# A change to a kernel

A Trainium2 kernel in raw Bass. Each change is traced through the code before it is run; then its result is given, and at the end why.

## The inputs

From the reference program:

~~~python
D_MODEL = 1024
BATCH = 1
SEQ = 1024
DEPTH = 1
GRID_W = 64
CTX_LEN = 256
HEAD_DIM = 64
A_HEADS = 8
A_KV_HEADS = 2
A_WINDOW = 128
A_BLOCK = 128
B_HEADS = 8
NA_MAX_KH = 8
NA_KW = 16
NA_ROW_BLOCK = 2
A_WIDTH = A_HEADS * HEAD_DIM
A_KV_WIDTH = A_KV_HEADS * HEAD_DIM
B_WIDTH = B_HEADS * HEAD_DIM
MIX_WIDTH = A_WIDTH + B_WIDTH
IN_COLS = A_WIDTH + 2 * A_KV_WIDTH + 3 * B_WIDTH
FFN_HIDDEN = -(-8 * D_MODEL // (3 * 256)) * 256
N_MOD = 6
ROPE_BASE = 10000.0
EPS = 1e-6
CHUNK = 64
D_MIX = D_MODEL
D_A = D_MIX // 2
D_B = D_MIX - D_A
A_HEADS_2 = 4
A_HEAD_DIM = D_A // A_HEADS_2
B_HEADS_2 = 4
B_DK = D_B // 2
B_DV = D_B
B_HEAD_K = B_DK // B_HEADS_2
B_HEAD_V = B_DV // B_HEADS_2
B_GATE_RANK = 16
B_GATE_TAU = 16.0
D_FF = 4 * D_MODEL
D_IN = 2 * D_A + 2 * B_DK + 2 * B_DV + B_GATE_RANK
_drawn_inputs = setup_inputs
def setup_inputs(seed=0):
    out = dict(first_inputs(seed))
    for name, value in second_inputs(seed + 1).items():
        if name != "x":
            out[name + "_2"] = value
    return out
def setup_inputs(seed=0):
    import zlib
    import numpy as np
    out = dict(_drawn_inputs(seed))
    spreads = {}
    factors = {'norm1_g': 4.218,
     'qn_a': 8.0,
     'kn_a': 8.0,
     'sink_a': 8.0,
     'qn_b': 8.0,
     'kn_b': 8.0,
     'rpb_b': 8.0,
     'on_a': 3.521,
     'on_b': 3.519,
     'norm2_g': 2.826,
     'gmlp_ln_g_2': 19.262,
     'gmlp_ln_b_2': 45.446,
     'gla_out_g_2': 10.122,
     'gmlp_bs_2': 8.0,
     'gmlp_out_g_2': 6.361,
     'post_mix_g_2': 2.957,
     'pre_ff_g_2': 2.773,
     'post_ff_g_2': 3.1}
    for name, (base, spread) in spreads.items():
        noise = np.random.default_rng([zlib.crc32(name.encode()), seed]).standard_normal(out[name].shape)
        drawn = base * np.exp(spread * noise) if base else spread * noise
        out[name] = __import__('jax').numpy.asarray(drawn.astype(out[name].dtype))
    for name, factor in factors.items():
        out[name] = (out[name] * factor).astype(out[name].dtype)
    return out
~~~

## The kernel

This version passes the check below. Parts that the changes do not touch are left out, as marked.

~~~python
from contextlib import ExitStack
import numpy as np
import concourse.bass as bass
from concourse import mybir
F32 = mybir.dt.float32
F32R = mybir.dt.float32r
ALU = mybir.AluOpType
ACT = mybir.ActivationFunctionType
AX_X = mybir.AxisListType.X
ds = bass.ds
P = 128
D = 1024
S = 1024
CTX = 256
NT = S // P
NC = CTX // P
KT = D // P
HD = 64
A_KV = 128
# ... lines 20 to 22 left out
PN = 256
# ... lines 24 to 35 left out
def bcast(ap, axis, n):
    shape = list(ap.shape)
    return ap.unsqueeze(axis).broadcast_to(shape[:axis] + [n] + shape[axis:])
def program(nc, t, out):
    BASE, TOP = 16512, 229344
    place = [BASE]
    def at(name, shape, dt, offset):
        return nc.alloc_sbuf_tensor_at(name, [P] + shape, dt, offset=offset)
# ... lines 44 to 47 left out
        return offset
    def fixed(name, shape, dt=F32):
        n = 4
        for x in shape:
            n *= x
        return at(name, shape, dt, region(n))
    ident = fixed("ident", [P])
    pick_at = place[0]
    pick_x = fixed("pick_x", [P])
    pick_c = fixed("pick_c", [P])
    head_gain_at = place[0]
    head_gain = fixed("head_gain", [4, HD])
    neg_sink = fixed("neg_sink", [8])
    row_mask = fixed("row_mask", [NI])
    col_mask = fixed("col_mask", [GRID])
    neg_half = fixed("neg_half", [40])
    cond = fixed("cond", [2, KT])
    sumsq = fixed("sumsq", [16])
    msq = fixed("msq", [16])
    rstd = fixed("rstd", [16])
    junk = at("junk", [D], mybir.dt.bfloat16, region(2 * D))
    hsum = fixed("hsum", [10, 4])
    hms = fixed("hms", [10, 4])
    hrs = fixed("hrs", [10, 4])
# ... lines 72 to 83 left out
    ht_hi = at("ht_hi", [KT, S], F32R, ht)
    ht_lo = at("ht_lo", [KT, S], F32R, ht + 32768)
    mod_w = at("mod_w", [8, 2048], F32, ht)
    xn = at("xn", [2, D], F32, xnr)
    rot = at("rot", [4, PN], F32, xnr)
    hsq_at = place[0]
    hsq = fixed("hsq", [2, PN])
    mod_q = at("mod_q", [PN], F32, xnr + 6144)
    mod_row = at("mod_row", [PN], F32, xnr + 7168)
    mod_part = at("mod_part", [2, PN], F32, xnr)
    q_nat = at("q_nat", [NT, D], F32, nat)
    k_off = nat + NT * D * 4
# ... lines 96 to 105 stand in the diff
    probs, masked = probs_s[:, :, 8:], masked_s[:, :, 8:]
    prob_t = [at("prob_t0", [2, 7 * P], F32, ring + 13440), at("prob_t1", [2, 7 * P], F32, xnr)]
    edge = at("edge", [2, NE, GRID], F32, ring + 20608)
    inner = at("inner", [2, CTX + NI * GRID], F32, ring + 27776)
    o_t = at("o_t", [P], F32, ring + 34432)
# ... lines 111 to 125 left out
    rpb_pad = nc.dram_tensor("rpb_pad", [RPAD + 8 * RPH + RPAD], F32, kind="Internal").ap()
    RPL = RPAD + 8 * RPH + RPAD
    rpb_skew = nc.dram_tensor("rpb_skew", [GRID * (RPL + 1)], F32, kind="Internal").ap()
    mod_dram = nc.dram_tensor("mod_dram", [4, D], F32, kind="Internal").ap()
    ctx = ExitStack()
    with ctx:
        ps = ctx.enter_context(nc.psum_tensor("ps", [P, 8, 512], F32))
        def sem(name):
            return ctx.enter_context(nc.semaphore(name))
        early_sems = []
        def early(name):
# ... lines 137 to 143 stand in the diff
        cond_in, pe_consts_in = early("cond_in"), early("pe_consts_in")
# ... lines 145 to 154 stand in the diff
        modb_in, neg_done = early("modb_in"), early("neg_done")
        hn_done, hg_done, roped = early("hn_done"), early("hg_done"), early("roped")
        skewed, pad_done, bias_in = early("skewed"), early("pad_done"), early("bias_in")
        mod2_landed, modx_part, modx_q, modx_row, modx_b, modx_out, modx_stored = (
            early(x) for x in ("mod2_landed", "modx_part", "modx_q", "modx_row", "modx_b", "modx_out", "modx_stored"))
        kt_tr, kt_hi, kt_lo = early("kt_tr"), early("kt_hi"), early("kt_lo")
        band_in = early("band_in")
        out_landed, quarter_hi = early("out_landed"), early("quarter_hi")
        on_in = early("on_in")
# ... lines 164 to 170 left out
        T_C, T_X, T_O, T_Z, T_M = 0, 2, 10, 18, 26
        def panel_of(w, col):
            return w[0].rearrange("(k p) n -> p k n", p=P)[:, :, col:col + PN] if isinstance(col, int) else \
                w[0].rearrange("(k p) n -> p k n", p=P)[:, :, ds(col, PN)]
        def stage_up():
            return stage[:, :].rearrange("p (k n) -> p k n", k=KT)
        CTX_COLS = [512, 1280, 1536, 1792, 2048]
        done = ExitStack()
        block = done.enter_context(nc.Block())
        def load_weights(sp, p, source, dst=None):
            if isinstance(p, int) and p in SECOND:
                if p > 1:
                    sp.wait_ge(w_lo_done, p - 1)
                sp.dma_start(stage_2[:, :].rearrange("p (k n) -> p k n", k=KT), source).then_inc(w_landed_2, 16)
                return
            if isinstance(p, int) and p - 1 in SECOND:
                sp.wait_ge(w_lo_done, p - 1)
            elif not isinstance(p, int) or p > 0:
                sp.wait_ge(w_lo_done, p)
            sp.dma_start(stage_up() if dst is None else dst, source).then_inc(w_landed, 16)
# ... lines 191 to 202 left out
        def sync_x(sp):
            for p in range(8):
                for m in (2 * p, 2 * p + 1):
# ... lines 206 to 213 left out
                    sp.dma_start(mod_b[0:1, :], t["b_mod"][0:1, 2 * D + m * PN:2 * D + (m + 1) * PN]).then_inc(modb_in, 16)
                if p < 7:
                    sp.wait_ge(modx_part, 2 * p + 2)
                    sp.dma_start(stage_up(), panel_of(t["w_in"], (p + 2) * PN)).then_inc(w_landed, 16)
            sp.wait_ge(modx_row, 16)
            sp.dma_start(mod_flat(15), mod_row[0:1, :]).then_inc(modx_stored, 16)
        def norm_tile(pool, j, before, width, groups=1):
            cols = slice(groups * j, groups * j + groups)
            pool.wait_ge(ss_done, before + j + 1)
            if before + j == 0:
                pool.wait_ge(ready, 1)
            pool.tensor_scalar(msq[:, cols], sumsq[:, cols], 1.0 / width, EPS, ALU.mult, ALU.add).then_inc(ms_done, 1)
            pool.wait_ge(ms_done, before + j + 1)
            if before:
                pool.wait_ge(xn_done, before)
            pool.tensor_tensor(rstd[:, cols], msq[:, cols], neg_half[:, cols], ALU.pow).then_inc(rs_done, 1)
        def sum_tile(act, j, before, source):
            if before + j:
                act.wait_ge(ss_done, before + j)
# ... lines 233 to 247 stand in the diff
            pe.wait_ge(xn_done, before + j + 1)
            if before:
                pe.wait_ge(tl_done, before + j - 1)
            for k in range(KT):
                mm = pe.transpose(ps[:, bank0 + step * b + k // 4, (k % 4) * P:(k % 4 + 1) * P],
                                  xn[:, b, k * P:(k + 1) * P], ident[:, :])
            mm.then_inc(tr_done, 1)
        def tile_cols(x, j):
            return x[:, :, j * P:(j + 1) * P] if isinstance(j, int) else x[:, :, ds(j * P, P)]
        def turned_hi(act, j, b, before, bank0=4, at=0, step=2):
            act.wait_ge(tr_done, before + 1)
            act.wait_ge(tr_done, before + j + 1)
            act.activation(tile_cols(ht_hi, j + at), turned(b, bank0, step), ACT.Copy).then_inc(th_done, 1)
# ... lines 261 to 295 stand in the diff
            if p < P_O:
                return dense_done, D_X + NT * (p - P_X + 1)
            return dense_done, D_O + NT * (p - P_O + 1)
        def split_hi(act, p, slot, used=None):
            act.wait_ge(*weights_landed(p))
            if used is None and p >= 2:
                used = panel_used(p - 2)
            if used is not None:
                act.wait_ge(*used)
            act.activation(w_hi[:, slot, :], staged(p)[:, :], ACT.Copy).then_inc(w_hi_done, 1)
        def split_lo(dve, p, slot):
            dve.wait_ge(w_hi_done, p + 1)
            dve.tensor_tensor(w_lo[:, slot, :], staged(p)[:, :], w_hi[:, slot, :].bitcast(F32), ALU.subtract).then_inc(w_lo_done, 1)
        def rows_pe(pe, p, slot, tiles, tiles_before, d0, lag=4, at=0, bank_of=None, weights=None):
            pe.wait_ge(w_lo_done, p + 1)
            views = [w[:, :] for w in weights] if weights else [w[:, slot, :] for w in (w_hi, w_lo)]
            wh, wl = (w.rearrange("p (k n) -> p k n", k=KT) for w in views)
            for j in range(tiles):
                pe.wait_ge(tl_done, tiles_before + j + 1)
                if not isinstance(d0, int) or d0 + j >= lag:
                    pe.wait_ge(dense_evac, d0 + j + 1 - lag)
                bank = (bank_of or bank_of_row)(j)
                for k in range(KT):
                    a, b = (x[:, k, (at + j) * P:(at + j + 1) * P] for x in (ht_hi, ht_lo))
                    pe.matmul(bank, a, wh[:, k, :], start=(k == 0), stop=False)
                    pe.matmul(bank, a, wl[:, k, :], start=False, stop=False)
                    mm = pe.matmul(bank, b, wh[:, k, :], start=False, stop=(k == KT - 1))
                mm.then_inc(dense_done, 1)
                yield j
# ... lines 325 to 328 left out
        X_PANELS = [("q", 0, PN, 0, True), ("q", PN, PN, 0, True), ("k", 0, A_KV, 1, True),
                    ("q", AW, PN, 2, False), ("q", AW + PN, PN, 2, False),
                    ("k", A_KV, PN, 3, False), ("k", A_KV + PN, PN, 3, False),
                    ("v", A_KV, PN, None, False), ("v", A_KV + PN, PN, None, False)]
        C_PANELS = [("k", 0, A_KV, 1, False), ("k", A_KV, PN, 3, False), ("k", A_KV + PN, PN, 3, False),
                    ("v", A_KV, PN, None, False), ("v", A_KV + PN, PN, None, False)]
        D_X = NC * len(C_PANELS)
        D_O = D_X + NT * len(X_PANELS)
        def each_tile(eng, tiles):
            if tiles < 4:
                for j in range(tiles):
                    yield j, j
            else:
# ... lines 342 to 368 stand in the diff
            return nat[:, ds(j, 1), col:col + width].squeeze(1)
        def head_rows(panel, tiles, t0):
            kind, col, width, _, _ = panel
            if kind == "q" and col < AW:
                return q_nat[:, t0:t0 + tiles, 0:AW].rearrange("p t (i j d) -> p t i j d", j=2, d=HD)[:, :, :, col // PN, :]
            return (q_nat if kind == "q" else k_nat)[:, t0:t0 + tiles, col:col + width].rearrange("p t (h d) -> p t h d", d=HD)
        def heads_scale(dve, panel, tiles, t0, n):
            rows = head_rows(panel, tiles, t0)
            dve.wait_ge(hrs_done, n + 1)
            dve.tensor_tensor(rows, rows, bcast(hrs[:, 0:tiles, 0:panel[2] // HD], 3, HD), ALU.mult).then_inc(hn_done, 1)
        def heads_dve(dve, panel, before, p_next, tiles, t0, d0, sq0, n, mods=None):
            if p_next is not None:
                split_lo(dve, p_next, p_next % 2)
            if before is not None:
                heads_scale(dve, before, tiles, t0, n - 1)
            kind, col, width, gain, _ = panel
            for j in range(tiles):
                if kind != "v":
                    dve.wait_ge(dense_evac, d0 + j + 1)
                    if j == 0 and n:
                        dve.wait_ge(hms_done, n)
                    dve.tensor_reduce(hsum[:, j, 0:width // HD],
                                      hsq[:, j % 2, 0:width].rearrange("p (h d) -> p h d", d=HD),
                                      AX_X, ALU.add).then_inc(hsum_done, 1)
                if mods is not None and j >= 4:
                    mods(j)
# ... lines 395 to 398 left out
        def pool_roots(pool, panel, tiles, n, sums):
            H = panel[2] // HD
            pool.wait_ge(hsum_done, sums)
            if n:
                pool.wait_ge(hrs_done, n)
            pool.tensor_scalar(hms[:, 0:tiles, 0:H], hsum[:, 0:tiles, 0:H], 1.0 / HD, EPS, ALU.mult, ALU.add).then_inc(hms_done, 1)
            pool.wait_ge(hms_done, n + 1)
            if n:
                pool.wait_ge(hn_done, n)
            half = neg_half[:, 0:tiles * H].rearrange("p (t h) -> p t h", h=H)
            pool.tensor_tensor(hrs[:, 0:tiles, 0:H], hms[:, 0:tiles, 0:H], half, ALU.pow).then_inc(hrs_done, 1)
        def pool_gains(pool, panel, tiles, t0, n):
            kind, col, width, gain, turn = panel
            H = width // HD
            rows = head_rows(panel, tiles, t0)
# ... lines 414 to 447 left out
        def modx_pe_sum(pe, m):
            pe.wait_ge(modx_q, m + 1)
            pe.matmul(ps[0:1, 5, 0:PN], pick_x[:, 0:1], mod_q[:, :], start=True, stop=True).then_inc(modx_b, 1)
        def modx_dve_part(dve, m):
            dve.wait_ge(modx_part, m + 1)
            if m == 0:
                dve.wait_ge(tl_done, T_O)
# ... lines 455 to 466 left out
        def keys_pe(pe):
            pe_turn_q(pe, 0, 0, 0)
            pe.wait_ge(dense_evac, D_O)
            pe.wait_ge(modx_row, 16)
            for j in range(10):
                if j >= 3:
                    pe.wait_ge(kt_lo, j - 2)
                for h in range(5):
                    col = A_KV + P * h if h < 4 else 0
                    mm = pe.transpose(ps[:, 2 * (j % 3) + h // 4, (h % 4) * P:(h % 4 + 1) * P], k_nat[:, j, col:col + P], ident[:, :])
                mm.then_inc(kt_tr, 1)
        def keys_act(act):
            act.wait_ge(*panel_used(P_O - 1))
            act_q(act, 0, 0, 0)
            for j in range(10):
                act.wait_ge(kt_tr, j + 1)
                act.activation(kt[:, :, 0, j * P:(j + 1) * P], turned_keys(j), ACT.Copy).then_inc(kt_hi, 1)
        def keys_dve(dve):
            dve_q(dve, 0, 0, 0)
            for j in range(10):
                dve.wait_ge(kt_hi, j + 1)
                dve.tensor_tensor(kt[:, :, 1, j * P:(j + 1) * P], turned_keys(j), kt[:, :, 0, j * P:(j + 1) * P].bitcast(F32),
                                  ALU.subtract).then_inc(kt_lo, 1)
        def pool_x(pool):
# ... lines 491 to 553 stand in the diff
            return 32 * ph + NB * i + n
        def quad(ph, i, n):
            return 8 * ph + 2 * i + n // 4
        def local(ph, n):
            if ph == A:
                first, last = max(n - 1, 0), min(n + 1, NT - 1)
                return first, P * (last - first + 1), first - (n - 1)
# ... lines 561 to 565 left out
        def chunks(ph, n):
            first, width, _ = local(ph, n)
# ... lines 568 to 588 left out
        def keys_of(ph, i, j, part, a, width):
            rows = slice(HD * j, HD * j + HD)
# ... lines 591 to 605 left out
        def pe_scores(pe, ph, i, n):
            u = unit(ph, i, n)
            first, width, _ = local(ph, n)
# ... lines 609 to 634 left out
        def pe_values(pe, ph, i, n):
# ... lines 636 to 641 left out
            for c, (tile, rows) in enumerate(every):
                for j in range(2):
                    col = HD * j if ph == A else A_KV + P * i + HD * j
# ... lines 645 to 679 left out
        def act_exp(act, ph, i, n, j):
            u = unit(ph, i, n)
            _, width, _ = local(ph, n)
# ... lines 683 to 692 left out
        def act_p(act, ph, i, n):
# ... lines 694 to 697 left out
            cols, source = turned_p(ph, n)
# ... lines 699 to 735 left out
        def dve_min(dve, ph, i, n, j):
            u = unit(ph, i, n)
            first, width, at0 = local(ph, n)
# ... lines 739 to 746 left out
            both = ps[:, 2 * j:2 * j + 2, :].rearrange("p a n -> p (a n)")
# ... lines 748 to 767 left out
        def dve_p(dve, ph, i, n):
# ... lines 769 to 772 left out
            cols, source = turned_p(ph, n)
# ... lines 774 to 877 left out
        def out_scale(dve, j):
            dve.wait_ge(rs_done, T_O + j + 1)
            dve.wait_ge(tr_done, T_O + j - 1)
            dst, root = out_row[j % 2], [rstd[:, 2 * j + g:2 * j + g + 1] for g in range(2)]
# ... lines 882 to 886 left out
            dve.scalar_tensor_tensor(out=dst[:, AW:D], in0=q_nat[:, j, AW:D], scalar=root[1], in1=on_ab[:, AW:D],
                                     op0=ALU.mult, op1=ALU.mult).then_inc(xn_done, 1)
        def out_turn(pe, j):
            pe.wait_ge(xn_done, T_O + j + 1)
            pe.wait_ge(tl_done, T_O + j - 1)
# ... lines 892 to 894 left out
            mm.then_inc(tr_done, 1)
# ... lines 896 to 913 left out
        def last_pool(pool):
            for j in range(NT - 1):
                norm_tile(pool, j, T_O, AW, 2)
        @block.sync
        def _(sp):
            sp.dma_start(cond[:, 0, :], t["c"][0].rearrange("(p k) -> p k", k=KT)).then_inc(cond_in, 16)
            sp.dma_start(cond[:, 1, :], t["c_ctx"].rearrange("(p k) -> p k", k=KT)).then_inc(cond_in, 16)
            sp.dma_start(ident[:, :], t["k_ident"]).then_inc(pe_consts_in, 16)
            sp.dma_start(pick_x[:, :], t["k_pick"][0]).then_inc(pe_consts_in, 16)
            sp.dma_start(pick_c[:, :], t["k_pick"][1]).then_inc(pe_consts_in, 16)
# ... lines 924 to 949 stand in the diff
            sync_attention(sp)
        @block.gpsimd
        def _(pool):
            pool.memset(neg_half[:, :], -0.5).then_inc(ready, 1)
            pool.memset(zero_row[:, :], 0.0).then_inc(ready, 1)
            norms_pool(pool, NC, T_C, D)
            pool_c(pool)
            pool_x(pool)
            last_pool(pool)
        @block.tensor
        def _(pe):
# ... lines 961 to 967 stand in the diff
                w = mod_w[:, j, :].rearrange("p (k n) -> p k n", k=KT)
                for k in range(KT):
                    g = k % 4
# ... lines 971 to 981 stand in the diff
                for b in range(2):
                    p = 2 * i + b
                    for j in rows_pe(pe, P_X + p, (P_X + b) % 2, NT, T_X, D_X + NT * p):
                        m = 2 * p + (j - 4) // 2
# ... lines 986 to 989 left out
            for _ in rows_pe(pe, P_X + 8, (P_X + 8) % 2, NT, T_X, D_X + NT * 8):
# ... lines 991 to 995 left out
        def _(act):
            act.wait_ge(cond_in, 32)
            act.activation(cond[:, :, :], cond[:, :, :], ACT.Silu).then_inc(cond_done, 1)
            act.wait_ge(ctx_landed, 16)
# ... lines 1000 to 1006 stand in the diff
            for j in range(NT):
                act.wait_ge(dense_done, D_X + NT * 8 + j + 1)
                act.activation(v_nat[:, j, X_PANELS[8][1]:X_PANELS[8][1] + PN], ps[:, j % 4, 0:PN], ACT.Copy).then_inc(dense_evac, 1)
            keys_act(act)
# ... lines 1011 to 1013 left out
        def _(dve):
            dve.memset(ps[:, 0:2, 0:PN], 0.0).then_inc(banks_clear, 1)
            for j in range(8):
                dve.wait_ge(part_done, j + 1)
                if j >= 2:
# ... lines 1019 to 1042 stand in the diff
                dve.tensor_scalar(head_gain[:, g, :], head_gain[:, g, :], -HD ** -0.5, None, ALU.mult).then_inc(neg_done, 1)
            dve.tensor_scalar(neg_sink[:, :], neg_sink[:, :], -1.0, None, ALU.mult).then_inc(neg_done, 1)
            n = 3
            last = None
            for q, panel in enumerate(X_PANELS):
# ... lines 1048 to 1050 left out
                heads_dve(dve, panel, last, P_X + q + 1 if q < 8 else None, NT, 0, D_X + NT * q, 6 + NT * q, n, mods if q < 8 else None)
                last, n = (panel, n + 1) if panel[0] != "v" else (None, n)
# ... lines 1053 to 1058 left out
        g1_in, mod2_in, norm2_in = sem("g1_in"), sem("mod2_in"), sem("norm2_in")
        merged, gain2_done, x1_stored, y_done = sem("merged"), sem("gain2_done"), sem("x1_stored"), sem("y_done")
# ... lines 1061 to 1068 left out
        LOOK = 5
# ... lines 1070 to 1072 left out
        def seven(tag, n, kinds, w_up, w_down, rows_at, t_at, act_at, s_at, side_at, tiny_at, first=None):
# ... lines 1074 to 1077 left out
            if first is None:
# ... lines 1079 to 1081 left out
                (f.sq, f.ms, f.rs, f.scaled, f.rows, f.mixed, f.turned, f.hi7, f.lo7, f.w_sum, f.w_hi, f.w_lo, f.made, f.kept,
                 f.joined, f.silu_done, f.acted, f.act_sum, f.sum_stored, f.t_sum, f.a2_hi, f.a2_lo, f.w2_hi, f.w2_lo,
                 f.step_done, f.bank_done, f.y_copy, f.y_add) = (sem(f"ff_{x}") for x in names)
                f.w_in = [sem(f"ff_w_in{i}") for i in range(2)]
                f.raw_stored = [sem(f"ff_raw_stored{i}") for i in range(2)]
                f.a2_in = [sem(f"ff_a2_in{i}") for i in range(LOOK)]
                f.w2_in = [sem(f"ff_w2_in{i}") for i in range(LOOK)]
# ... lines 1089 to 1113 left out
            rows = at(f"{tag}_rows", [NT, D], F32, rows_at)
# ... lines 1115 to 1168 left out
            def turn_block(pe, g, j):
# ... lines 1170 to 1176 left out
                source = (half(4 + j, 1), half(j, 0), half(4 + j, 0), half(4 + j, 1), half(j, 1))[g]
# ... lines 1178 to 1210 left out
            def load(sp, q):
                c, kind = q // per, q % per
# ... lines 1213 to 1249 left out
            def bank(q, b):
# ... lines 1251 to 1389 left out
            U = [at(f"{tag}_u{c}", [512], F32, ht + 2048 * od[c]) for c in range(n)]
            V = [at(f"{tag}_v{c}", [512], F32, ht + 2048 * ev[c]) for c in range(n)]
            B = [at(f"{tag}_b{i}", [512], F32, x) for i, x in enumerate(side_at)]
# ... lines 1393 to 1407 left out
            def step_sp(sp, s):
# ... lines 1409 to 1420 left out
                if i == 0:
                    sp.wait_ge(f.made, f0.made + 7 * (Q - 1) + (P5 if c < 8 else P3) + 1)
                    dst, src = U[c], w_rows(c, 0, 0)
                elif i in (1, 4):
                    dst, src = B[s % LOOK], w_rows(c, 0, 1)
                elif i == 2:
                    dst, src = V[c], w_rows(c, 1, 1)
                elif i == 5:
                    dst, src = V[c], w_rows(c, 1, 0)
# ... lines 1430 to 1451 left out
            def t_sum(dve, s):
                i, c = s // n, s % n
                if i in (1, 2, 4, 5):
# ... lines 1455 to 1458 left out
                    x, y, dst = {1: (B[s % LOOK], U[c], U[c]), 2: (V[c], U[c], U[c]), 4: (V[c], B[s % LOOK], V[c]),
# ... lines 1460 to 1473 left out
            def tile_mm(pe, s, j, last):
                i, c, r = s // n, s % n, s % 4
                bank, cols = down_bank(i, j), slice(j * P, (j + 1) * P)
# ... lines 1477 to 1634 left out
        f1 = seven("swiglu", CH1, "gu", ("w_gate", "w_up"), "w_down", k_off, (nat, nat + 16384, k_off + 32768),
                   (k_off + 8192, k_off), k_off + 16384, units(ht, 14, 24, 26, 28, 30), head_gain_at)
# ... lines 1637 to 1872 left out
        gain_z = at("gain_z", [D], F32, k_off + 2048 * 18)
# ... lines 1874 to 1921 left out
        def swiglu_act(act):
            def beside(act, s):
                if s == 3 * N1 + 4:
                    act.wait_ge(*weights_landed(P_Z))
                    act.activation(z0_hi[:, :], z0_raw[:, :], ACT.Copy).then_inc(w_hi_done, 1)
# ... lines 1927 to 1940 left out
        def swiglu_dve(dve):
# ... lines 1942 to 1950 left out
            def last(j):
# ... lines 1952 to 1954 left out
                dve.tensor_tensor(product[:, :], f1.down_bank(6, j), g2[:, 0:512], ALU.mult).then_inc(x2_last, 1)
                dve.wait_ge(x2_last, 2 * j + 1)
                dve.tensor_tensor(part, part, product[:, :], ALU.add).then_inc(x2_last, 1)
            def scaled(j):
# ... lines 1959 to 1965 stand in the diff
                    if r == when:
                        finish(m)
                r = s - 5 * N1
                for m, when in enumerate((4, 6, 8, 10)):
# ... lines 1970 to 1975 left out
                if s == 3 * N1 + 6:
                    dve.wait_ge(w_hi_done, P_Z + 1)
                    dve.tensor_tensor(z0_lo[:, :], z0_raw[:, :], z0_hi[:, :].bitcast(F32), ALU.subtract).then_inc(w_lo_done, 1)
# ... lines 1979 to 1991 left out
        VW = D // 2
        KW = D // 4
        RANK = 16
# ... lines 1995 to 2006 left out
        x2_stored, gz_in, lr_in, lr_ones, lr_split, lr_done, lr_evac, z_done = (sem(x) for x in (
            "x2_stored", "gz_in", "lr_in", "lr_ones", "lr_split", "lr_done", "lr_evac", "z_done"))
        GELU = ACT.Gelu_apprx_tanh
        Z_PANELS = [(zv, 0, GELU), (zv, PN, GELU), (zu, 0, GELU), (zu, PN, GELU), (zq, 0, ACT.Copy), (zk, 0, ACT.Copy),
# ... lines 2011 to 2023 left out
        CH = 64
# ... lines 2025 to 2097 left out
        def roots(pool, total, n_done, done_sem, step, ms, rs, width, calls=0):
# ... lines 2099 to 2103 left out
        def low_rank_pe(pe):
            pe.wait_ge(lr_split, 2)
            pe.wait_ge(dense_evac, D_Z + NT)
            for h in range(2):
                bank = ps[0:RANK, 4 + h, :]
# ... lines 2109 to 2139 left out
        def sums_pe(pe, g):
# ... lines 2141 to 2143 left out
            for c in range(2):
                rows = slice(CH * c, CH * c + CH)
# ... lines 2146 to 2149 left out
            for c in range(2):
                rows = slice(CH * c, CH * c + CH)
# ... lines 2152 to 2170 left out
        def updates(pe, j):
# ... lines 2172 to 2178 left out
            for h in range(GH):
                for c in range(2):
                    rows = slice(CH * c, CH * c + CH)
                    dst = ps[CH * (h % 2):CH * (h % 2) + CH, 4 + c, (h // 2) * P:(h // 2 + 1) * P]
# ... lines 2183 to 2186 left out
        def scores_of(pe, j):
# ... lines 2188 to 2191 left out
            for h in range(GH):
                rows = slice(CH * (h % 2), CH * (h % 2) + CH)
                pe.matmul(ps[:, 4 + h % 2, (2 + h // 2) * P:(3 + h // 2) * P], qk_t[rows, j % 2, 2 + h // 2, :], qk_t[rows, j % 2, h // 2, :],
                          start=True, stop=True)
        def mixed_values(pe, j):
# ... lines 2197 to 2203 left out
            for a in range(2):
# ... lines 2205 to 2207 left out
                for c in range(2):
                    for b in range(2):
                        rows, cols = slice(CH * b, CH * b + CH), slice(CH * c, CH * c + CH)
# ... lines 2211 to 2280 left out
        def between_act(act, g):
            if g in (2, 4):
                turned_qk(act, g // 2 - 1)
            if g % 2 and 7 <= g < 22:
# ... lines 2285 to 2293 left out
                for h in range(GH):
                    last = act.activation(junk[:, VW + h * P:VW + (h + 1) * P], ps[:, 6 + h % 2, (h // 2) * P:(h // 2 + 1) * P], ACT.Square,
                                          accum_out=o_sq[:, j, h:h + 1])
                last.then_inc(o_evac, 1)
        def evict_z(act, p, j):
            dst, col, fn = Z_PANELS[p]
            act.wait_ge(dense_done, D_Z + NT * p + j + 1)
            more = {"accum_out": vsum[:, p, j:j + 1]} if dst is zv else {}
            bank = upper_bank(j) if p == 0 else lower_pair(j) if p >= 7 else bank_of_row(j)
# ... lines 2303 to 2811 left out
    P=128
# ... lines 2813 to 2854 left out
~~~

## The check

Each version is built for the chip and then run in the instruction-level simulator with its race detector on. The run must end, and the outputs must be finite and agree with the reference within bounds. A version can fail by a data race, a semaphore race, a deadlock, NaN or inf, wrong values, a read of memory that it has not written, or a refusal by the build. The simulator fills memory that was never written with NaN and refuses most reads of bytes that still belong to an earlier tile.

## Change 1, to the kernel above

~~~diff
--- before.py
+++ after.py
@@ -96,10 +96,13 @@
     v_off = k_off + 10 * KVW * 4
     k_nat = at("k_nat", [10, KVW], F32, k_off)
     v_nat = at("v_nat", [10, KVW], F32, v_off)
-    mod_1 = at("mod_1", [4, D], F32, k_off)
-    norm1 = at("norm1", [D], F32, v_off)
+    xn_pair = [xn, at("xn_2", [2, D], F32, k_off)]
+    vec_rows = at("vec_rows", [P], F32, k_off + 8192)
+    vec_cols = at("vec_cols", [24], F32, k_off + 8704)
+    mod_cols = at("mod_cols", [2, 16], F32, k_off + 8832)
+    gain_cols = at("gain_cols", [2, KT], F32, k_off + 8960)
+    picks = at("picks", [2, P], F32, pick_at)
     ctx_in = at("ctx_in", [NC, D], F32, v_off + 4096)
-    shift_x, gain_x, shift_c, gain_c = (mod_1[:, j, :] for j in range(4))
     kt = at("kt", [5, 2, S + CTX], F32R, ht)
     probs_s = at("probs", [2, 8 + CTX + NI * GRID], F32, ring)
     masked_s = at("masked", [2, 8 + CTX + NI * GRID], F32, ring + 6720)
@@ -137,7 +140,8 @@
             early_sems.append(nc.alloc_semaphore(name=name))
             return early_sems[-1]
         consts_in = early("consts_in")
-        mod1_in = early("mod1_in")
+        vec_in, vec_turned, vec_ready, cols_done = early("vec_in"), early("vec_turned"), early("vec_ready"), early("cols_done")
+        y_made = early("y_made")
         modw_in = [early(f"modw_in{j}") for j in range(8)]
         ctx_landed = early("ctx_landed")
         x_in = [sem(f"x_in{j}") for j in range(NT)]
@@ -145,10 +149,9 @@
         banks_clear = early("banks_clear")
         ready = sem("ready")
         cond_done = early("cond_done")
-        part_done, part_evac, mod_done, mod_added = early("part_done"), early("part_evac"), early("mod_done"), early("mod_added")
+        part_done, part_evac, mod_done = early("part_done"), early("part_evac"), early("mod_done")
         w_landed, w_landed_2, w_hi_done, w_lo_done = sem("w_landed"), sem("w_landed_2"), sem("w_hi_done"), sem("w_lo_done")
         ss_done, ms_done, rs_done = sem("ss_done"), sem("ms_done"), sem("rs_done")
-        xs_done = sem("xs_done")
         xn_done, tr_done, th_done, tl_done = sem("xn_done"), sem("tr_done"), sem("th_done"), sem("tl_done")
         dense_done, dense_evac = sem("dense_done"), sem("dense_evac")
         hsum_done, hms_done, hrs_done = early("hsum_done"), early("hms_done"), early("hrs_done")
@@ -233,15 +236,15 @@
             if j == 0 and before:
                 act.wait_ge(ms_done, before)
             act.activation(junk[:, :], source, ACT.Square, accum_out=sumsq[:, j:j + 1]).then_inc(ss_done, 1)
-        def scale_tile(dve, j, b, before, source, gain, shifted):
+        def scale_tile(dve, j, b, before, source, gain):
             dve.wait_ge(rs_done, before + j + 1)
             if before:
                 dve.wait_ge(tr_done, before + j - 1)
             dve.scalar_tensor_tensor(out=xn[:, b, :], in0=source, scalar=rstd[:, j:j + 1] if isinstance(j, int) else rstd[:, ds(j, 1)],
-                                     in1=gain, op0=ALU.mult, op1=ALU.mult).then_inc(xs_done if shifted else xn_done, 1)
-        def shift_tile(pool, j, shifts, shift):
-            pool.wait_ge(xs_done, shifts + j + 1)
-            pool.tensor_tensor(xn[:, j % 2, :], xn[:, j % 2, :], shift, ALU.add).then_inc(xn_done, 1)
+                                     in1=gain, op0=ALU.mult, op1=ALU.mult).then_inc(xn_done, 1)
+        def root_tile(eng, j, before, rows):
+            eng.wait_ge(rs_done, before + j + 1)
+            eng.tensor_scalar(rows, rows, rstd[:, j:j + 1], None, ALU.mult).then_inc(xn_done, 1)
         def turned(b, bank0=4, step=2):
             return ps[:, bank0 + step * b:bank0 + step * b + 2, :].rearrange("p a (k n) -> p (a k) n", n=P)
         def turn_tile(pe, j, b, before, bank0=4, step=2):
@@ -261,35 +264,35 @@
         def turned_lo(dve, j, b, before, bank0=4, at=0, step=2):
             dve.wait_ge(th_done, before + j + 1)
             dve.tensor_tensor(tile_cols(ht_lo, j + at), turned(b, bank0, step), tile_cols(ht_hi, j + at).bitcast(F32), ALU.subtract).then_inc(tl_done, 1)
-        def norms_pool(pool, n, before, width, groups=1, shift=None, shifts=0):
-            for j in range(n + 1):
-                if j < n:
-                    norm_tile(pool, j, before, width, groups)
-                if j and shift is not None:
-                    shift_tile(pool, j - 1, shifts, shift)
-        def turn_pe(pe, n, before):
-            if before == 0:
-                pe.wait_ge(mod_added, 16)
-            with pe.Fori(0, n // 2) as i:
-                for b in range(2):
-                    turn_tile(pe, 2 * i + b, b, before)
-        def turn_act(act, n, before, used, at=0):
-            if used is not None:
-                act.wait_ge(*panel_used(used))
-            with act.Fori(0, n // 2) as i:
-                for b in range(2):
-                    turned_hi(act, 2 * i + b, b, before, at=at)
-        def turn_dve(dve, n, before, source, gain, shifted=False, at=0):
+        def norms_pool(pool, n, before, width, groups=1):
+            for j in range(n):
+                norm_tile(pool, j, before, width, groups)
+        def pair_turn(pe, i, rows):
+            if i:
+                pe.wait_ge(y_made, i)
             for b in range(2):
-                scale_tile(dve, b, b, before, source(b), gain, shifted)
-            if n > 2:
-                with dve.Fori(1, n // 2) as i:
-                    for b in range(2):
-                        j = 2 * i + b
-                        turned_lo(dve, j - 2, b, before)
-                        scale_tile(dve, j, b, before, source(j), gain, shifted)
+                pe.wait_ge(xn_done, 2 * i + b + 1)
+                for k in range(KT):
+                    mm = pe.transpose(ps[:, 4 + 2 * b + k // 4, (k % 4) * P:(k % 4 + 1) * P], rows[:, b, k * P:(k + 1) * P], ident[:, :])
+                mm.then_inc(tr_done, 1)
+        def pair_modulated(dve, i):
+            which = 1 if i == 0 else 0
+            dve.wait_ge(tr_done, 2 * i + 2)
+            both = ps[:, 4:8, :].rearrange("p (b a) (k n) -> p b (a k) n", b=2, n=P)
+            for k in range(KT):
+                done_y = dve.tensor_scalar(xn_pair[i % 2][:, :, k * P:(k + 1) * P], both[:, :, k, :], gain_cols[:, which, k:k + 1],
+                                           mod_cols[:, which, k:k + 1], ALU.mult, ALU.add)
+            done_y.then_inc(y_made, 1)
+        def pair_rows(i, b):
+            return xn_pair[i % 2][:, b, :].rearrange("p (k n) -> p k n", n=P)
+        def pair_hi(act, i, at):
+            act.wait_ge(y_made, i + 1)
             for b in range(2):
-                turned_lo(dve, n - 2 + b, b, before, at=at)
+                act.activation(tile_cols(ht_hi, at + b), pair_rows(i, b), ACT.Copy).then_inc(th_done, 1)
+        def pair_lo(dve, i, at):
+            for b in range(2):
+                dve.wait_ge(th_done, 2 * i + b + 1)
+                dve.tensor_tensor(tile_cols(ht_lo, at + b), pair_rows(i, b), tile_cols(ht_hi, at + b).bitcast(F32), ALU.subtract).then_inc(tl_done, 1)
         def panel_used(p):
             if p < P_X:
                 return dense_done, NC * (p + 1)
@@ -342,27 +345,27 @@
                 with eng.Fori(0, tiles // 4) as i:
                     for b in range(4):
                         yield 4 * i + b, b
-        def heads_act(act, panel, p_next, tiles, t0, d0, sq0):
+        def heads_act(act, panel, p_next, tiles, t0, d0, sq0, bank0=0):
             kind, col, width, gain, _ = panel
             if p_next is not None:
                 split_hi(act, p_next, p_next % 2)
             for j, b in each_tile(act, tiles):
                 act.wait_ge(dense_done, d0 + 1)
                 act.wait_ge(dense_done, d0 + j + 1)
-                bank = ps[:, b, 0:PN]
+                bank = ps[:, bank0 + b, 0:PN]
                 if kind == "v":
                     act.activation(row_tile(v_nat, t0 + j, col, PN), bank, ACT.Copy).then_inc(dense_evac, 1)
                     continue
                 if width < PN:
-                    act.activation(row_tile(v_nat, t0 + j, 0, A_KV), ps[:, b, A_KV:PN], ACT.Copy)
+                    act.activation(row_tile(v_nat, t0 + j, 0, A_KV), bank[:, A_KV:PN], ACT.Copy)
                 if kind == "q" and col < AW:
                     act.activation(row_tile(q_nat, t0 + j, 0, AW).rearrange("p (i j d) -> p i j d", j=2, d=HD)[:, :, col // PN, :],
-                                   ps[:, b, 0:width].rearrange("p (i d) -> p i d", d=HD), ACT.Copy)
+                                   bank[:, 0:width].rearrange("p (i d) -> p i d", d=HD), ACT.Copy)
                 else:
-                    act.activation(row_tile(q_nat if kind == "q" else k_nat, t0 + j, col, width), ps[:, b, 0:width], ACT.Copy)
+                    act.activation(row_tile(q_nat if kind == "q" else k_nat, t0 + j, col, width), bank[:, 0:width], ACT.Copy)
                 if not (isinstance(j, int) and sq0 + j < 2):
                     act.wait_ge(hsum_done, sq0 + j - 1)
-                act.activation(hsq[:, b % 2, 0:width], ps[:, b, 0:width], ACT.Square).then_inc(dense_evac, 1)
+                act.activation(hsq[:, b % 2, 0:width], bank[:, 0:width], ACT.Square).then_inc(dense_evac, 1)
         def row_tile(nat, j, col, width):
             if isinstance(j, int):
                 return nat[:, j, col:col + width]
@@ -491,63 +494,49 @@
             for q, panel in enumerate(X_PANELS[:7]):
                 pool_heads(pool, panel, NT, 0, 3 + q, 6 + NT * (q + 1))
         C_AT = NT - NC
-        TILE_OF = 2
-        TURNS = [(0, 1), (2, 3), (4,), (5,), (6, 7)]
         def pool_c(pool):
-            for j in range(2):
-                norm_tile(pool, j, T_X, D)
-            for j in range(2):
-                shift_tile(pool, j, NC, shift_x)
-            for s, turns in enumerate(TURNS):
-                for j in turns:
-                    if j + 2 < NT:
-                        norm_tile(pool, j + 2, T_X, D)
-                        shift_tile(pool, j + 2, NC, shift_x)
-                if s < 3:
-                    pool_roots(pool, C_PANELS[s], NC, s, NC * (s + 1))
+            for i in range(NT // 2):
+                for j in (2 * i, 2 * i + 1):
+                    norm_tile(pool, j, T_X, D)
+                for j in (2 * i, 2 * i + 1):
+                    root_tile(pool, j, T_X, q_nat[:, j, :])
+                if i < 3:
+                    pool_roots(pool, C_PANELS[i], NC, i, NC * (i + 1))
             for s in range(3):
                 pool_gains(pool, C_PANELS[s], NC, NT, s)
         def pe_c(pe):
-            for s, turns in enumerate(TURNS):
-                for b in rows_pe(pe, s, s % 2, NC, T_C, NC * s, lag=2, at=C_AT):
-                    if b < len(turns):
-                        turn_tile(pe, turns[b], turns[b] % 2, T_X)
+            for s in range(5):
+                for b in rows_pe(pe, s, s % 2, NC, T_C, NC * s, lag=4, at=C_AT, bank_of=lambda j, s=s: ps[:, 2 * (s % 2) + j, 0:PN]):
+                    if b == 0 and 1 <= s < 4:
+                        pair_turn(pe, s, q_nat[:, 2 * s - 2:2 * s, :])
+            pair_turn(pe, 4, q_nat[:, 6:8, :])
         def act_c(act):
-            def x_sum(j):
-                if j < NT:
+            def x_sums(i):
+                for j in (2 * i, 2 * i + 1):
                     act.wait_ge(x_in[j], 16)
                     sum_tile(act, j, T_X, q_nat[:, j, :])
-            def turn(j):
-                x_sum(j + 2)
-                if j == C_AT:
-                    act.wait_ge(dense_done, D_X)
-                turned_hi(act, j, j % 2, T_X)
-            for j in range(2):
-                x_sum(j)
-            for s, turns in enumerate(TURNS):
+            for s in range(5):
                 split_hi(act, s + 1, (s + 1) % 2)
-                if s < 4:
-                    turn(turns[0])
-                heads_act(act, C_PANELS[s], None, NC, NT, NC * s, NC * s)
-                for j in turns[1 if s < 4 else 0:]:
-                    turn(j)
+                if s == 0:
+                    x_sums(0)
+                else:
+                    if s == 4:
+                        act.wait_ge(dense_done, D_X)
+                    if s < 4:
+                        pair_hi(act, s, 2 * s - 2)
+                heads_act(act, C_PANELS[s], None, NC, NT, NC * s, NC * s, bank0=2 * (s % 2))
+                if s < 3:
+                    x_sums(s + 1)
+            pair_hi(act, 4, 6)
         def dve_c(dve):
-            def x_scaled(j):
-                if j < NT:
-                    scale_tile(dve, j, j % 2, T_X, q_nat[:, j, :], gain_x, True)
-            def turn(j):
-                turned_lo(dve, j, j % 2, T_X)
-                x_scaled(j + 2)
-            for j in range(2):
-                x_scaled(j)
             last, n = None, 0
-            for s, turns in enumerate(TURNS):
-                if s < 4:
-                    turn(turns[0])
-                heads_dve(dve, C_PANELS[s], last, s + 1, NC, NT, NC * s, NC * s, n)
+            for s in range(5):
+                split_lo(dve, s + 1, (s + 1) % 2)
+                if s:
+                    pair_modulated(dve, s)
+                    pair_lo(dve, s, 2 * s - 2)
+                heads_dve(dve, C_PANELS[s], last, None, NC, NT, NC * s, NC * s, n)
                 last, n = (C_PANELS[s], n + 1) if C_PANELS[s][0] != "v" else (None, n)
-                for j in turns[1 if s < 4 else 0:]:
-                    turn(j)
         A, B = 0, 1
         NB = NT
         def unit(ph, i, n):
@@ -924,26 +913,27 @@
             for j in range(8):
                 w = t["w_mod"][0].rearrange("(p k) n -> p k n", k=KT)[:, :, j * PN:(j + 1) * PN]
                 sp.dma_start(mod_w[:, j, :].rearrange("p (k n) -> p k n", k=KT), w).then_inc(modw_in[j], 16)
-                if j == 1:
-                    for d in range(2):
-                        sp.dma_start(mod_1[:, 2 * d:2 * d + 2, :].rearrange("p a b -> p (a b)"),
-                                     t["b_mod"][0, 0:2 * D].partition_broadcast(P)).then_inc(mod1_in, 16)
-                    sp.dma_start(norm1[:, :], t["norm1_g"][0].partition_broadcast(P)).then_inc(mod1_in, 16)
-                if j == 3:
+                if j == 0:
+                    sp.dma_start(vec_rows[0:16, :], t["b_mod"][0, 0:2 * D].rearrange("(k n) -> k n", n=P)).then_inc(vec_in, 16)
+                    sp.dma_start(vec_rows[16:24, :], t["norm1_g"][0].rearrange("(k n) -> k n", n=P)).then_inc(vec_in, 16)
+                if j == 2:
                     sp.dma_start(ctx_in[:, :, :], t["ctx"][0].rearrange("(t p) d -> p t d", p=P)).then_inc(ctx_landed, 16)
-            load_weights(sp, 0, panel_of(t["w_in"], CTX_COLS[0]))
+                if j == 5:
+                    load_weights(sp, 0, panel_of(t["w_in"], CTX_COLS[0]))
+            load_weights(sp, 1, panel_of(t["w_in"], CTX_COLS[1]))
             for j in range(NT):
                 sp.dma_start(q_nat[:, j, :], t["x"][0, j * P:(j + 1) * P, :]).then_inc(x_in[j], 16)
                 if j == 3:
-                    load_weights(sp, 1, panel_of(t["w_in"], CTX_COLS[1]))
+                    load_weights(sp, 2, panel_of(t["w_in"], CTX_COLS[2]))
+                if j == 5:
+                    load_weights(sp, 3, panel_of(t["w_in"], CTX_COLS[3]))
             sp.dma_start(rope[:, :, :, :], t["k_rope"]).then_inc(consts_in, 16)
             for j, name in enumerate(("qn_a", "kn_a", "qn_b", "kn_b")):
                 sp.dma_start(head_gain[:, j, :], t[name][0].partition_broadcast(P)).then_inc(consts_in, 16)
             sp.dma_start(neg_sink[:, :], t["sink_a"][0].partition_broadcast(P)).then_inc(consts_in, 16)
             sp.dma_start(row_mask[:, :], t["k_row_mask"]).then_inc(consts_in, 16)
             sp.dma_start(col_mask[:, :], t["k_col_mask"]).then_inc(consts_in, 16)
-            for j in range(2, 5):
-                load_weights(sp, j, panel_of(t["w_in"], CTX_COLS[j]))
+            load_weights(sp, 4, panel_of(t["w_in"], CTX_COLS[4]))
             for j in range(2):
                 load_weights(sp, P_X + j, panel_of(t["w_in"], j * PN))
             sync_x(sp)
@@ -961,7 +951,11 @@
             pe.wait_ge(pe_consts_in, 48)
             pe.wait_ge(cond_done, 1)
             pe.wait_ge(banks_clear, 1)
+            pe.wait_ge(vec_in, 32)
+            pe.transpose(ps[:, 3, 0:24], vec_rows[0:24, :], ident[0:24, 0:24]).then_inc(vec_turned, 1)
             for j in range(8):
+                if j == 7:
+                    pair_turn(pe, 0, ctx_in[:, :, :])
                 pe.wait_ge(modw_in[j], 16)
                 if j >= 2:
                     pe.wait_ge(part_evac, j - 1)
@@ -971,11 +965,9 @@
                     mm = pe.matmul(ps[32 * g:32 * g + 2, j % 2, 0:PN], cond[:, :, k], w[:, k, :], start=(k < 4), stop=(k >= 4))
                 mm.then_inc(part_done, 1)
                 pe.wait_ge(part_evac, j + 1)
-                if j >= 1:
-                    pe.wait_ge(mod_added, 2 * j)
-                pe.matmul(ps[:, 2, 0:PN], pick_x[:, :], mod_part[:, j % 2, :], start=True, stop=True).then_inc(mod_done, 1)
-                pe.matmul(ps[:, 3, 0:PN], pick_c[:, :], mod_part[:, j % 2, :], start=True, stop=True).then_inc(mod_done, 1)
-            turn_pe(pe, NC, T_C)
+                for e in range(2):
+                    col = 2 * (2 * j + e)
+                    pe.matmul(ps[:, 2, col:col + 2], mod_part[:, j % 2, e * P:(e + 1) * P], picks[:, :, 0], start=True, stop=True).then_inc(mod_done, 1)
             pe_c(pe)
             pe.wait_ge(dense_evac, D_X)
             with pe.Fori(0, 4) as i:
@@ -1000,7 +992,7 @@
             for j in range(NC):
                 sum_tile(act, j, T_C, ctx_in[:, j, :])
             split_hi(act, 0, 0)
-            turn_act(act, NC, T_C, None, at=C_AT)
+            pair_hi(act, 0, C_AT)
             act_c(act)
             for n, panel in enumerate(X_PANELS[:8]):
                 heads_act(act, panel, P_X + n + 1, NT, 0, D_X + NT * n, 6 + NT * n)
@@ -1019,24 +1011,23 @@
                     dve.wait_ge(mod_done, 2 * j - 2)
                 dve.tensor_copy(mod_part[:, j % 2, :], ps[:, j % 2, 0:PN]).then_inc(part_evac, 1)
                 if j == 0:
-                    dve.wait_ge(mod1_in, 48)
-                dve.wait_ge(mod_done, 2 * j + 2)
-                for d in range(2):
-                    dst = mod_1[:, 2 * d + j // 4, (j % 4) * PN:(j % 4 + 1) * PN]
-                    dve.tensor_tensor(dst, ps[:, 2 + d, 0:PN], dst, ALU.add).then_inc(mod_added, 1)
-            dve.wait_ge(mod_added, 16)
-            dve.scalar_tensor_tensor(out=gain_c, in0=gain_c, scalar=1.0, in1=norm1[:, :], op0=ALU.add, op1=ALU.mult).then_inc(mod_added, 1)
-            for j in range(NC):
-                if j == 0:
-                    dve.wait_ge(mod_added, 17)
-                scale_tile(dve, j, j, T_C, ctx_in[:, j, :], gain_c, True)
-                dve.wait_ge(xs_done, j + 1)
-                dve.tensor_tensor(xn[:, j, :], xn[:, j, :], shift_c, ALU.add).then_inc(xn_done, 1)
-            dve.scalar_tensor_tensor(out=gain_x, in0=gain_x, scalar=1.0, in1=norm1[:, :], op0=ALU.add, op1=ALU.mult).then_inc(mod_added, 1)
-            split_lo(dve, 0, 0)
-            for j in range(NC):
-                turned_lo(dve, j, j, T_C, at=C_AT)
-            dve.wait_ge(mod_added, 18)
+                    dve.wait_ge(vec_turned, 1)
+                    dve.tensor_copy(vec_cols[:, :], ps[:, 3, 0:24]).then_inc(vec_ready, 1)
+                if j == 5:
+                    for b in range(NC):
+                        root_tile(dve, b, T_C, ctx_in[:, b, :])
+                if j == 6:
+                    split_lo(dve, 0, 0)
+            dve.wait_ge(mod_done, 16)
+            dve.wait_ge(vec_ready, 1)
+            dve.tensor_tensor(mod_cols[:, :, :], ps[:, 2, 0:32].rearrange("p (m w) -> p w m", w=2), bcast(vec_cols[:, 0:16], 1, 2),
+                              ALU.add).then_inc(cols_done, 1)
+            dve.wait_ge(cols_done, 1)
+            dve.scalar_tensor_tensor(out=gain_cols[:, :, :], in0=mod_cols[:, :, KT:16], scalar=1.0, in1=bcast(vec_cols[:, 16:24], 1, 2),
+                                     op0=ALU.add, op1=ALU.mult).then_inc(cols_done, 1)
+            dve.wait_ge(cols_done, 2)
+            pair_modulated(dve, 0)
+            pair_lo(dve, 0, C_AT)
             dve_c(dve)
             dve.wait_ge(consts_in, 16 * 8)
             for g in (0, 2):
@@ -1959,7 +1950,7 @@
                 if j == 0:
                     dve.wait_ge(gz_in, 16)
                 x2_ready(dve, j)
-                scale_tile(dve, j, j % 2, T_Z, f1.y[:, j, :], gain_z[:, :], False)
+                scale_tile(dve, j, j % 2, T_Z, f1.y[:, j, :], gain_z[:, :])
             def beside(dve, s):
                 r = s - 4 * N1
                 for m, when in enumerate((3, 4, 5, 6)):
~~~

### Trace

1. The hunks in order.
 - Layout: `mod_1`, `norm1` go; `xn_2`, `vec_rows`, `vec_cols`, `mod_cols`, `gain_cols` enter at k_off; `picks` overlays `pick_x`/`pick_c`.
 - Semaphores: `vec_in`, `vec_turned`, `vec_ready`, `cols_done`, `y_made` added; `mod1_in`, `mod_added`, `xs_done` removed.
 - Helpers: `scale_tile` loses its flag; `root_tile` and the `pair_*` functions replace the shift and turn functions (banks 4 to 7).
 - `heads_act` gains `bank0`.
 - `pool_c`, `pe_c`, `act_c`, `dve_c` are reordered around pairs 1 to 4.
 - Sync: vector loads and weight loads move.
 - PE, ACT, DVE preludes: modulation becomes columns of bank 2; bank 3 holds 24 transposed vectors.
 - The later `scale_tile` caller drops an argument.

2. Bytes of the new names. `xn_2` takes k_off+0 to 8192, `vec_rows` to 8704, `vec_cols` 96 bytes to 8800, `mod_cols` 8832 to 8960, `gain_cols` 64 bytes to 9024. None overlap. Context keys go to tiles 8 and 9 of `k_nat`, with a row of 640 floats: from 20480. `ctx_in` starts at v_off+4096, beyond 25600. X key panels do write tiles 0 to 3, but their dense results follow `tl_done` of the X pairs, which follows the last reads of `xn_2` and the columns. Clear.

3. Does `picks` read written bytes? It starts at `pick_at`, and `pick_x`, `pick_c` are two adjacent 512-byte regions if `region` packs them; its body is left out, but their sizes are aligned. `pe.wait_ge(pe_consts_in, 48)` covers both loads. Column 0 suffices, since the passing `modx_pe_sum` uses `pick_x[:, 0:1]` as the picking vector.

4. Values of the columns. For j, e the matmul has lhsT `mod_part[:, j % 2, e * P:(e + 1) * P]` (128x128) and rhs 128x2, so bank 2 column 2(2j+e)+w holds modulation element (2j+e)*128+p. At j=0: columns 0 to 3; j=3: 12 to 15; j=7: 28 to 31. Each matmul has start=True. The Trainium skill's PSUM page says this clears bits and not data, and each is a complete group, so earlier columns survive. The `p (m w) -> p w m` view gives [P,2,16], matching `bcast(vec_cols[:, 0:16], 1, 2)`. The vectors are 16 rows of b_mod and 8 of norm1, transposed with a 24x24 identity. Elements 0:8 are shift and 8:16 gain, w=0 x and w=1 context; `which` is 1 for pair 0. The formula (1+gain)*norm then x*gain+shift is the old one after transposition.

5. Prelude ordering. `mod_part` slot reuse at DVE j=2 waits `mod_done` 2, at j=7 waits 12: two increments per j, so j-2 is finished. PE waits `part_evac` j+1 before reading. Bank 3 is copied after `vec_turned`. Bank 2 is read only after `mod_done` 16. `vec_ready`, `cols_done` 1 and 2 close the DVE read-after-writes, which the Trainium skill's VectorE page says the DRAIN does not close. `xn` overlays `mod_part`; `pair_modulated(dve, 0)` follows `mod_done` 16, so the readers are finished.

6. Pair 0 and possible circular waits. ACT squares `ctx_in`, Pool gives `rs_done` 1 and 2, DVE at j=5 scales in place and raises `xn_done` to 2. PE reads at j=7. DVE at j=6 needs `w_hi_done` 1, from weights issued after mod load 5. None needs PE's j=7. Then `y_made` 1 releases ACT's writes into ht. Those bytes were `mod_w`; was it still being read? `mod_done` 16 precedes `y_made`, and matmuls complete in program order, so all its reads are over.

7. Pair shapes. `both` is [P,2,8,128]; slice k is [P,2,128], with strides 1024 and 1, matching the output slice. The scalar pointers are SBUF fp32 [P,1]. Eight writes with the increment on the last: the engine is strict FIFO, per the skill's tensor page, and each op drains before the next begins. ACT waits `y_made` i+1; DVE's own reads in `pair_lo` come behind `th_done`, which follows that wait.

8. Buffer reuse. Pair 2 rewrites `xn`: ACT's reads of pair 0 ended at `th_done` 2, which DVE waited for, and DVE's own reads come before its `y_made` 2, which PE waits for ahead of the transposes whose `tr_done` 6 DVE waits for. Pairs 3 and 4 repeat this with `th_done` 4 and 6. Banks 4 to 7 are rewritten by PE only after `y_made` i. Pool scales `q_nat` only after `rs_done`, behind the square reads and `x_in`; PE waits `xn_done` 3,4 for pair 1, 5,6 for pair 2 and 9,10 for pair 4. Two engines raise `xn_done`; can their increments be confused? Pool's first x root is behind `pool.wait_ge(xn_done, before)`, so DVE's two come first.

9. Dense banks. s=0 uses 0,1; s=1 uses 2,3; s=4 uses 0,1. With lag 4, d=4 waits `dense_evac` 1, d=9 waits 6: the previous tenant each time. `heads_act` reads `bank0=2*(s%2)` plus b, the same banks. At s=0 banks 0,1 were released by `part_evac` 8; banks 2,3 were read before `y_made` 1, hence before `tl_done`.

10. Circular waits in the C loop. s=1: PE tile 0 needs `w_lo_done` 2 (DVE s=0), then transposes pair 1; DVE needs `tr_done` 4; ACT needs `y_made` 2, then evacuates; DVE then scales panel 0 with `hrs_done` 1, given by Pool after x roots 0,1. Pool i=1 needs `ss_done` 6, from ACT's sums after s=0. s=3: `xn_done` 8 comes from Pool i=2 before its `pool_roots`. s=4 is the sharp point: DVE waits `th_done` 9 before `heads_dve`, while ACT does `heads_act` first. That panel is "v", with no `hsum_done` wait, and PE's rows need `dense_evac` 5 and 6 only. PE then turns pair 4, and ACT follows. No cycle.

11. Columns 6 and 7 of ht hold context until the last C matmul. ACT waits `dense_done` D_X = 10 at s=4 before `pair_hi(act, 4, 6)`; DVE's low part follows by `th_done`. Final counts for `tr_done`, `xn_done`, `th_done`, `tl_done` are all 10 = T_O, as later code expects.

12. Weight loads. `SECOND` and `weights_landed` are left out. Both branches of `load_weights` keep order: load 1 waits at most `w_lo_done` 1, load 2 waits 1 or 2, load 3 waits 2 or 3, load 4 waits 3 or 4. A wait for 3 ahead of x tiles 6,7 needs ACT and DVE at s=1, which need x tiles 0 to 3. It holds. `split_lo(dve, 0, 0)` now runs during modulation; the address of `w_lo` is left out, and nothing printed puts it over live data.

13. The riskiest new access is pair 4's write over the context columns, closed by `act.wait_ge(dense_done, D_X)`; next is `xn` over `mod_part`, closed by `dve.wait_ge(mod_done, 16)`. No fault was found in the printed lines; the forecast is a pass, with the hidden placements as the remaining doubt.

Verdict before the run: it passes the check (chance of passing: 82 in 100).

### Result

The version read memory that it had not written, or went out of bounds.

~~~text
RuntimeError: Attempt to read data for sbuf tensor picks_89 (id: 46) accessed memory that's potentially conflicting with
  - pick_x_50 (line 43, 
~~~

## Trying a fix

The message refuses a read through `picks_89` (id 46), because its bytes potentially conflict with `pick_x_50`; the rest is cut. The change adds `picks = at("picks", [2, P], F32, pick_at)` over the separately allocated `pick_x` and `pick_c`. The sync engine's loads write those two names only. PE then uses `picks[:, :, 0]` as the right operand of the bank 2 matmuls, so a tensor never written under its own name reads bytes owned by another. Step 3 asked only whether the bytes and the wait for 48 were right. The repair needs one owner for all 1024 bytes: allocate `picks` at that place and make `pick_x` and `pick_c` its slices, so every existing load and use keeps its text. The other new overlays printed are written under their own names before being read.

~~~diff
--- before.py
+++ after.py
@@ -54,6 +54,6 @@
     ident = fixed("ident", [P])
     pick_at = place[0]
-    pick_x = fixed("pick_x", [P])
-    pick_c = fixed("pick_c", [P])
+    picks = fixed("picks", [2, P])
+    pick_x, pick_c = picks[:, 0, :], picks[:, 1, :]
     head_gain_at = place[0]
     head_gain = fixed("head_gain", [4, HD])
@@ -102,5 +102,4 @@
     mod_cols = at("mod_cols", [2, 16], F32, k_off + 8832)
     gain_cols = at("gain_cols", [2, KT], F32, k_off + 8960)
-    picks = at("picks", [2, P], F32, pick_at)
     ctx_in = at("ctx_in", [NC, D], F32, v_off + 4096)
     kt = at("kt", [5, 2, S + CTX], F32R, ht)
~~~

Both loads now write slices of the tensor that PE reads, and `pe_consts_in` at 48 still covers them. The space is the same 1024 bytes from `pick_at`, so later placements should not move. `pick_x[:, 0:1]` and `pick_x[:, :]` slice a view as they sliced the tensor. The remaining risks are a left-out use that needs a tensor rather than a view, and a second fault behind this early stop, such as the earlier `split_lo`. A pass is likely. Chance of passing: 77 in 100.

The patched version passed the check.

The run confirms that one owner for the bytes ends the refusal, and no second fault showed; the patched version was not run on a chip. If `region` packs both pieces, addresses and instructions are as before, so the patch only quiets the check. Nothing of the change is given up. That the space is "the same 1024 bytes" and later placements stay rests on the left-out body of `region`.

## Why change 1 failed

The deciding rule comes from the check's own statement: the simulator refuses most reads of bytes that still belong to an earlier tile, and the refusal shows that a write through the old name does not hand them over to the new one. Before the change, `pick_x[:, :]` and `pick_c[:, :]` were read under the names that their loads wrote, behind `pe.wait_ge(pe_consts_in, 48)`. A chip works on addresses, so only the checker would likely object (not run).

The trace in hindsight. Step 3 went wrong. It asked whether `picks` reads written bytes and closed on `pe.wait_ge(pe_consts_in, 48)` "covers both loads". That settles the time, and the address if `region` packs the two pieces, and assumes that a write through `pick_x` counts for a read through `picks`. The printed code shows `at` calling `nc.alloc_sbuf_tensor_at` with a new name, and the check's statement speaks of bytes that still belong to an earlier tile. Step 13 then ranked two ordered accesses as riskiest and left the alias out. Step 7's reason that "each op drains before the next begins" is also too strong, because a Vector instruction that is not held may start before the one ahead of it has finished; this had no part in the refusal.

Step 11 explains `act.wait_ge(dense_done, D_X)` soundly: with D_X = 2 × 5 = 10 it guards `pair_hi(act, 4, 6)`, and the patched version keeps it. Step 8's statement that PE waits for `xn_done` 9 and 10 for pair 4 recounts correctly.

To carry over. When a change lays a new tensor name over bytes loaded under other names, look for a write under the new name to the bytes that it reads, before its first read, or make the old names slices of the new tensor; a semaphore on the old names' loads does not satisfy this simulator.
